# A change to a kernel

A Trainium2 kernel in raw Bass. Each change is traced through the code before it is run; then its result is given, and at the end why.

## The inputs

From the reference program:

~~~python
D_MODEL = 1024
BATCH = 1
SEQ = 512
DEPTH = 1
CHUNK = 64
Q_BLOCK = 128
GLA_HEADS = 4
GLA_DK = 128
GLA_DV = 256
GLA_RANK = 16
GLA_TAU = 16.0
GLA_QK = GLA_HEADS * GLA_DK
GLA_V = GLA_HEADS * GLA_DV
FOX_HEADS = 8
FOX_HD = 128
FOX_W = FOX_HEADS * FOX_HD
N_EXPERTS = 32
TOP_K = 4
D_FF = 1024
SWIGLU_LIMIT = 7.0
SWIGLU_ALPHA = 1.702
MOE_BLOCK = 128
LN_EPS = 1e-5
DEEPNORM_ALPHA = (2 * DEPTH) ** 0.25
DEEPNORM_BETA = (8 * DEPTH) ** -0.25
IN_SPLITS = (GLA_QK, GLA_QK, GLA_V, GLA_RANK, GLA_V, FOX_W, FOX_W, FOX_W, FOX_HEADS, D_MODEL, D_MODEL)
IN_COLS = sum(IN_SPLITS)
kernel_name = "gla_fox_gated_hybrid_moe_deepnorm"
_drawn_inputs = setup_inputs
def setup_inputs(seed: int = 0) -> dict:
    key = jax.random.key(seed)
    ks = jax.random.split(key, 24)
    L, D, E = DEPTH, D_MODEL, N_EXPERTS
    nrm = lambda k, shape: jax.random.normal(k, shape, jnp.float32)
    col_scale = np.ones((IN_COLS,), np.float32)
    off = 2 * GLA_QK
    col_scale[off:off + GLA_V] = DEEPNORM_BETA
    off = 2 * GLA_QK + GLA_V + GLA_RANK + GLA_V + 2 * FOX_W
    col_scale[off:off + FOX_W] = DEEPNORM_BETA
    w_in = nrm(ks[1], (L, D, IN_COLS)) * (D ** -0.5) * jnp.asarray(col_scale)
    return {
        "x": nrm(ks[0], (BATCH, SEQ, D)),
        "ln_in_g": 1.0 + 0.02 * nrm(ks[2], (D,)),
        "ln_in_b": 0.02 * nrm(ks[3], (D,)),
        "w_in": w_in,
        "w_gla_gate_up": nrm(ks[4], (L, GLA_RANK, GLA_QK)) * (GLA_RANK ** -0.5),
        "b_gla_gate": 1.0 + 0.5 * nrm(ks[5], (L, GLA_QK)),
        "g_gla_norm": 1.0 + 0.02 * nrm(ks[6], (L, GLA_DV)),
        "b_forget": 4.0 + 0.5 * nrm(ks[7], (L, FOX_HEADS)),
        "w_gla_proj": nrm(ks[8], (L, GLA_V, D)) * (GLA_V ** -0.5) * DEEPNORM_BETA,
        "w_fox_proj": nrm(ks[9], (L, FOX_W, D)) * (FOX_W ** -0.5) * DEEPNORM_BETA,
        "w_out": nrm(ks[10], (L, D, D)) * (D ** -0.5) * DEEPNORM_BETA,
        "ln_mix_g": 1.0 + 0.02 * nrm(ks[11], (L, D)),
        "ln_mix_b": 0.02 * nrm(ks[12], (L, D)),
        "w_router": nrm(ks[13], (L, D, E)) * (D ** -0.5),
        "b_router": 0.01 * nrm(ks[14], (L, E)),
        "w_gate_up": nrm(ks[15], (L, E, D, 2 * D_FF)) * (D ** -0.5) * DEEPNORM_BETA,
        "b_gate_up": 0.02 * nrm(ks[16], (L, E, 2 * D_FF)),
        "w_down": nrm(ks[17], (L, E, D_FF, D)) * (D_FF ** -0.5) * DEEPNORM_BETA,
        "b_down": 0.02 * nrm(ks[18], (L, E, D)),
        "ln_ffn_g": 1.0 + 0.02 * nrm(ks[19], (L, D)),
        "ln_ffn_b": 0.02 * nrm(ks[20], (L, D)),
    }
def setup_inputs(seed=0):
    import zlib
    import numpy as np
    out = dict(_drawn_inputs(seed))
    spreads = {}
    factors = {'w_gla_gate_up': 4.491,
     'g_gla_norm': 29.232,
     'b_forget': 57.112,
     'b_router': 6.92,
     'b_gate_up': 8.0,
     'b_down': 6.319,
     'ln_ffn_g': 8.042,
     'ln_ffn_b': 8.362,
     'w_fox_proj': 3.687}
    for name, (base, spread) in spreads.items():
        noise = np.random.default_rng([zlib.crc32(name.encode()), seed]).standard_normal(out[name].shape)
        drawn = base * np.exp(spread * noise) if base else spread * noise
        out[name] = __import__('jax').numpy.asarray(drawn.astype(out[name].dtype))
    for name, factor in factors.items():
        out[name] = (out[name] * factor).astype(out[name].dtype)
    return out
~~~

## The kernel

This version passes the check below. Parts that the changes do not touch are left out, as marked.

~~~python
import numpy as np
import concourse.bass as bass
from concourse import mybir
ALU = mybir.AluOpType
ACT = mybir.ActivationFunctionType
F32 = mybir.dt.float32
F32R = mybir.dt.float32r
BF16 = mybir.dt.bfloat16
I32 = mybir.dt.int32
U32 = mybir.dt.uint32
AX_X = mybir.AxisListType.X
P = 128
D = 1024
T = 512
TT = T // P
KT = D // P
# ... lines 17 to 22 left out
E = 32
# ... lines 24 to 29 left out
OVMAX = 16
# ... lines 31 to 42 left out
RAW, SPL = 4, 3
XRAW, XSPL = 6, 4
HK = KT // 2
# ... lines 46 to 57 left out
NCD = len(DENSE)
# ... lines 59 to 67 left out
GUC, DNC = KT, 4
STEPC = GUC + DNC
# ... lines 70 to 78 left out
        self.engine, self.sem, self.start, self.used = engine, sem, start, 0
# ... lines 80 to 88 left out
def build(nc, a, out):
    base = -(-nc.sbuf_base // 128) * 128
    def at(name, kb, shape, dtype=F32):
        return nc.alloc_sbuf_tensor_at(name, shape, dtype, offset=base + int(kb * 1024))
# ... lines 93 to 134 left out
    h2 = at("h2", 80, [P, TT, D])
    lnmix_g = at("lnmix_g", 160, [P, D])
    lnmix_b = at("lnmix_b", 164, [P, D])
    h2T = at("h2T", 128, [P, KT, T])
# ... lines 139 to 144 left out
    ovflag = at("ovflag", 106, [3 * E, 1])
# ... lines 146 to 164 left out
    bd = at("bd", 108, [P, D])
    row_t = at("row_t", 108, [P, D])
# ... lines 167 to 173 stand in the diff
    wlo2 = at("wlo2", 112, [P, CE], F32R)
    slots = at("slots", 124, [P, TT, P], F32R)
    slots1 = at("slots1", 126, [P, TT, P], F32R)
    xT1_hi = at("xT1_hi", 176, [P, KT, P], F32R)
    xT1_lo = at("xT1_lo", 120, [P, KT, P], F32R)
    pre = at("pre", 144, [P, 2, CE])
    xg = at("xg", 144, [P, D])
    xT_hi = at("xT_hi", 148, [P, KT, P], F32R)
    xT_lo = at("xT_lo", 152, [P, KT, P], F32R)
    gate_t = at("gate_t", 156, [P, FF])
    up_t = at("up_t", 160, [P, FF])
    act_t = at("act_t", 164, [P, FF])
    aT_hi = at("aT_hi", 168, [P, KT, P], F32R)
# ... lines 187 to 192 stand in the diff
    incl = at("incl", 193, [P, P])
    strict = at("strict", 193.5, [P, P])
# ... lines 195 to 198 left out
    w_rt = at("w_rt", 197.5, [P, KT, E])
    sm_raw = at("sm_raw", 198.5, [P, KT, RANK + FH])
    sm_hi = at("sm_hi", 199.25, [P, KT, RANK + FH], F32R)
    sm_lo = at("sm_lo", 200, [P, KT, RANK + FH], F32R)
# ... lines 203 to 233 left out
    queue = vec(4, 2)
# ... lines 235 to 241 left out
    psA = nc.alloc_psum_tensor("psA", [P, 4, 512], F32)
    psX = nc.alloc_psum_tensor("psX", [P, 4, 512], F32)
    psD, psT = psX[:, 0:2, :], psX[:, 2:4, :]
    h_dram = nc.dram_tensor("h_dram", [T, D], F32, kind="Internal").ap()
    h2_dram = nc.dram_tensor("h2_dram", [T, D], F32, kind="Internal").ap()
    list_dram = nc.dram_tensor("list_dram", [P * LE, 2], F32, kind="Internal").ap()
    acc_dram = nc.dram_tensor("acc_dram", [T, D], F32, kind="Internal").ap()
    bgu_dram = nc.dram_tensor("bgu_dram", [2, E * 2 * FF], F32R, kind="Internal").ap()
    bgu_rows = bgu_dram.rearrange("s (e c) -> s e c", e=E)
    S = nc.alloc_semaphore
# ... lines 252 to 260 left out
    h_norm, h_turned, hT_hi_s, hT_lo_s, h_out, h_back = (
# ... lines 262 to 270 stand in the diff
    ds_done, st_ready, go_done, otok_ready, go_turned, gla_out = (
# ... lines 272 to 281 left out
    pre_in = [S(f"pre_in{n}") for n in range(2)]
# ... lines 283 to 292 stand in the diff
    bd_in, gt_done, gT_ready = S("bd_in"), S("gt_done"), S("gT_ready")
# ... lines 294 to 299 left out
    gu_done, up_ev = S("gu_done"), S("up_ev")
    gate_min, silu_done, act_ready = S("gate_min"), S("silu_done"), S("act_ready")
    aturn_done, aT_hi_s, aT_lo_s = S("aturn_done"), S("aT_hi_s"), S("aT_lo_s")
# ... lines 303 to 308 stand in the diff
    none_left, match_seq = S("none_left"), S("match_seq")
# ... lines 310 to 318 left out
    def bcast(vector, n=D):
# ... lines 320 to 338 left out
    def tile_no(i, c):
        return STEPC * (i - 1) + GUC + c
    def down_used(i):
# ... lines 342 to 347 stand in the diff
        ss = c % XSPL
        return (whi[:, ss, :], wlo[:, ss, :]) if ss < SPL else (whi2[:], wlo2[:])
# ... lines 350 to 357 left out
    def logits_at(t):
        return psA[:, 2, 0:E] if t == TT - 1 else psX[:, 1, t * E:(t + 1) * E]
# ... lines 360 to 364 left out
    def _(sp):
        def load_x(t):
            sp.dma_start(xt[:, t, :], x_tiles[t]).then_inc(x_in[t], 16)
        def load_params():
# ... lines 369 to 380 left out
            sp.dma_start(bias_raw[:], a["b_gate_up"][0].rearrange("e (q c) -> (e q) c", c=512)).then_inc(bias_in, 16)
# ... lines 382 to 441 left out
        sp.wait_ge(y_out, 16 * (E - 2))
        finish(0)
        sp.wait_ge(routed, 1)
# ... lines 445 to 458 left out
    def _(pool):
# ... lines 460 to 543 left out
        def gather(tables, turned):
# ... lines 545 to 550 left out
            pool.sem_inc(gathers, 1)
            g.indirect_dma_start(xg[:], None, h2_dram, bass.IndirectOffsetOnAxis(ap=gidx[:, 0:1], axis=0),
                                 bounds_check=token_bound, oob_is_err=False).then_inc(xg_in, 16)
        def scatter(i):
            pool.wait_ge(y_ready, i + 1)
            if isinstance(i, int) and i == 0:
                pool.wait_ge(acc_out, 16 * TT)
            else:
                pool.wait_ge(y_out, 16 * i)
            pool.sem_inc(scatters, 1)
            g.indirect_dma_start(acc_dram, bass.IndirectOffsetOnAxis(ap=didx[:, 0:1], axis=0), y_t[:], None,
                                 bounds_check=token_bound, oob_is_err=False, compute_op=ALU.add).then_inc(y_out, 16)
# ... lines 563 to 568 stand in the diff
            g.dma_start(bd[32 * r:32 * (r + 1), :], a["b_down"][0]).then_inc(bd_in, 16)
        for t in range(TT):
# ... lines 571 to 574 left out
        pool.wait_ge(gu_done, 1)
        load_bgu(1)
# ... lines 577 to 579 left out
        pool.wait_ge(list_out, 16 * TT * TOPK)
        listed = list_dram.rearrange("(j a e) c -> a j e c", a=2, e=LE)
# ... lines 582 to 588 stand in the diff
            pool.wait_ge(ridx_ready, 1)
            pool.wait_ge(stage_ready, TT + t + 1)
            pool.wait_ge(y_out, 16 * (i - 1))
            g.indirect_dma_start(acc_dram, bass.IndirectOffsetOnAxis(ap=ridx[:, t:t + 1], axis=0), h2[:, t, :], None,
                                 bounds_check=token_bound, oob_is_err=False, compute_op=ALU.add).then_inc(bias_added, 16)
# ... lines 594 to 606 stand in the diff
            body(i, False)
        body(E - 2, False)
        pool.wait_ge(y_out, 16 * (E - 2))
# ... lines 610 to 624 left out
        with pool.If(count > 0):
# ... lines 626 to 628 left out
            pool.wait_ge(y_out, 16 * (E - 1))
            pool.sem_inc(scatters, 1)
            g.indirect_dma_start(acc_dram, bass.IndirectOffsetOnAxis(ap=ridx[:, 1:2], axis=0), y_t[:], None,
                                 bounds_check=token_bound, oob_is_err=False).then_inc(y_out, 16)
            with pool.Fori(0, count) as j:
                e = pool.value_load(ovtab[0:1, bass.ds(j, 1)], min_val=0, max_val=E - 1)
                gather(E + 4 + j, E + j)
                load_bgu(e)
# ... lines 637 to 641 left out
        pool.sem_inc(scatters, 1)
# ... lines 643 to 645 left out
    def _(act):
        s_ = nc.scalar
# ... lines 648 to 650 left out
        def dense_hi(c):
# ... lines 652 to 654 left out
            s_.copy(whi[:, c % SPL, :], raw[:, c % RAW, :]).then_inc(hi_ready, 1)
# ... lines 656 to 664 left out
        def x_root(t):
# ... lines 666 to 668 left out
            s_.activation(rstd[:, t:t + 1], asq[:, t:t + 1], ACT.Sqrt, bias=eps_c, scale=1.0 / D).then_inc(std_ready, 1)
        def h_hi(t):
            act.wait_ge(h_turned, t + 2)
            ps = psX[:, 2 * (t % 2):2 * (t % 2) + 2, :].rearrange("p b (k c) -> p (b k) c", k=4)
            s_.copy(hT_hi[:, :, t * P:(t + 1) * P], ps).then_inc(hT_hi_s, 1)
# ... lines 674 to 677 left out
        def row_stats(n, row, chain):
# ... lines 679 to 682 left out
            s_.activation(lstd[:, n:n + 1], lsum[:, 2 * n + 1:2 * n + 2], ACT.Sqrt, bias=eps_f,
                          scale=1.0 / D).then_inc(std_ready, 1)
        def final_stats(t, loaded, chain):
# ... lines 686 to 690 left out
            s_.activation(rstd[:, t:t + 1], asq[:, t:t + 1], ACT.Sqrt, bias=eps_f, scale=1.0 / D).then_inc(std_ready, 1)
# ... lines 692 to 698 left out
        s_.copy(lnin_g[:], psA[:, 0:2, :].rearrange("p b c -> p (b c)")).then_inc(lnin_ready, 1)
        h_hi_half(1)
        dense_hi(1)
        s_.copy(lnin_b[:], psA[:, 2:4, :].rearrange("p b c -> p (b c)")).then_inc(lnin_ready, 1)
# ... lines 703 to 711 left out
        s_.copy(sm_hi[:], sm_raw[:]).then_inc(small_hi, 1)
        act.wait_ge(bias_in, 16)
        s_.copy(bias_hi[:], bias_raw[:]).then_inc(small_hi, 1)
        def evacuate(c, half):
# ... lines 716 to 720 left out
            if kind in BY_TOKEN:
                if kind == "gv" and half == 0:
                    act.wait_ge(h_out, 16 * TT)
                for t in (2 * half, 2 * half + 1):
                    src = psA[:, t, :]
                    pair = j // 2
                    if kind == "fv":
                        ins = s_.copy(fv[:, 4 * pair:4 * pair + 4, t, :], src.rearrange("p (h c) -> p h c", h=4))
                    else:
                        ins = s_.copy({"gk": gk, "gv": gv}[kind][:, t, 512 * pair:512 * (pair + 1)], src)
                    if t % 2 == 0:
                        ins.then_inc(act_half, 1)
            else:
                i = 2 * j + half
                src = psA[:, bank, :]
# ... lines 736 to 741 left out
                elif kind == "fk":
                    ins = s_.copy(fqk[j % 2][:, 1, half, :], src)
# ... lines 744 to 748 left out
        def log_sigmoid_tail(dst, src):
            seq.link(s_.activation(dst, src, ACT.Abs))
            seq.link(s_.activation(dst, dst, ACT.Exp, scale=-1.0))
# ... lines 752 to 767 stand in the diff
                s_.copy(la_hi[:], la[:]).then_inc(la_ready, 1)
            if s in (8, 9):
# ... lines 770 to 778 left out
            if s == 11:
                act.wait_ge(tot_done, 2)
                s_.copy(decay.rearrange("p h (t j) -> p (h t) j", j=2),
# ... lines 782 to 796 left out
            if s == FSLOT:
                act.wait_ge(f_done, 1)
                s_.copy(fcum, psX[:, 0, 0:TT * FH].rearrange("p (t h) -> p t h", t=TT)).then_inc(f_evac, 1)
# ... lines 800 to 803 left out
            if 2 <= q < ATT_SLOTS + 2:
                for b, (h, t) in enumerate(attention_tiles(q - 2)):
                    act.wait_ge(at_out, 2 * (q - 2) + b + 1)
                    s_.copy(foxT[:, h, t * P:(t + 1) * P], psX[:, 2 + b, 0:P]).then_inc(at_evac, 1)
# ... lines 808 to 813 left out
            if 1 <= q < ATT_SLOTS + 1:
                for b, (h, t) in enumerate(attention_tiles(q - 1)):
                    act.wait_ge(at_turn, 2 * (q - 1) + b + 1)
                    n = P * (t + 1)
                    s_.copy(probsT[:, b, 0:n], psX[:, 2 + b, 0:n]).then_inc(at_probT, 1)
            if GRS0 <= s < GRS0 + 4:
# ... lines 820 to 823 left out
                s_.copy(gr_hi[:, pair, :], gr[:, pair, :]).then_inc(gr_hi_s, 1)
# ... lines 825 to 832 left out
        for u in range(4):
            pair = slice(2 * u, 2 * u + 2)
            s_.copy(hT_hi[:, pair, :], foxT[:, pair, :]).then_inc(fox_hi, 1)
        for c in range(NPROJ + 2, NCD):
            dense_hi(c)
        def mix_high(i):
            act.wait_ge(dve_half, 2 * (NCD - NPROJ) - KT + i + 1)
            s_.copy(mix_hi[:, i, :], mix[:, i, :]).then_inc(mix_hi_s, 1)
        for i in range(4):
            mix_high(i)
        for j in range(4):
            raw_wait(act, NCD + j)
            act.wait_ge(half_done, 2 * (NCD - SPL + j // 2 + 1))
            s_.copy(wo_high(j), raw[:, (NCD + j) % RAW, :]).then_inc(wo_hi_s, 1)
# ... lines 847 to 851 left out
        def tile_hi(slot, uses, n, c):
# ... lines 853 to 855 left out
            else:
                act.wait_ge(tile_used, n - XSPL + 1)
            s_.copy(xsplit(c)[0], xraw(slot)).then_inc(hi_ready, 1)
        def pre_hi(n):
# ... lines 860 to 864 left out
            s_.copy(xsplit(n)[0], pre[:, n, :]).then_inc(hi_ready, 1)
        def step_hi(i, c):
            tile_hi(tile_slot(c), tile_uses(i, c), tile_no(i, c), c)
        def h2_turned_out(t):
            for half in range(2):
                act.wait_ge(h2_turned, 2 * t + half + 1)
                ps = psX[:, 2 + half, :].rearrange("p (k c) -> p k c", k=4)
                s_.copy(h2T[:, 4 * half:4 * half + 4, t * P:(t + 1) * P], ps).then_inc(h2T_evac, 1)
        def logits_out(t):
# ... lines 874 to 876 left out
            s_.copy(logitsT[:], psX[:, 0, 0:P]).then_inc(lg_out, 1)
# ... lines 878 to 899 left out
        def turned_hi(done, count, dst, sem):
            act.wait_ge(done, count)
            ps = psT.rearrange("p b (k c) -> p (b k) c", k=4)
            s_.copy(dst[:], ps).then_inc(sem, 1)
# ... lines 904 to 909 stand in the diff
            s_.activation(y_t[:], psD.rearrange("p b c -> p (b c)"), ACT.Copy,
                          scale=queue[:, 0, 1:2]).then_inc(y_ready, 1)
        def y_evac(i, free, src=psD):
            act.wait_ge(tile_used, down_used(i))
# ... lines 914 to 918 left out
        s_.copy(xT_hi[:], psA[:, 0:2, :].rearrange("p b (k c) -> p (b k) c", k=4)).then_inc(xT_hi_s, 1)
# ... lines 920 to 922 left out
        s_.copy(gT[:], psX[:, 2, 0:P]).then_inc(gT_ready, 1)
        step_hi(1, 0)
        turned_hi(xt_done, 2, xT1_hi, xT_hi_s)
# ... lines 926 to 931 left out
        for c in range(XSPL + 3, STEPC):
# ... lines 933 to 938 stand in the diff
        turned_hi(aturn_done, 2, aT_hi, aT_hi_s)
# ... lines 940 to 944 left out
        def body(i):
            second = isinstance(i, int) and i == 2
            for c in range(XSPL, STEPC):
# ... lines 948 to 951 left out
                if second and c == 9:
# ... lines 953 to 958 stand in the diff
            turned_hi(aturn_done, i + 1, aT_hi, aT_hi_s)
# ... lines 960 to 962 left out
        for c in range(XSPL, STEPC):
# ... lines 964 to 970 left out
        turned_hi(aturn_done, E, xT_hi, aT_hi_s)
# ... lines 972 to 979 left out
        act.wait_ge(tile_used, down_used(E - 1))
        row_stats(1, psA[:, 0:2, :].rearrange("p b c -> p (b c)"), fin)
        act.wait_ge(last_ready, 2)
        act.wait_ge(y_out, 16 * (E - 1))
        s_.copy(y_t[:], psA[:, 0:2, :].rearrange("p b c -> p (b c)")).then_inc(y_ready, 1)
        act.wait_ge(routed, 1)
        count = act.value_load(ovtab[0:1, 2 * OVMAX:2 * OVMAX + 1], min_val=0, max_val=OVMAX)
        with act.If(count > 0):
            with act.Fori(0, count) as j:
                turned_hi(xt_done, E + 1 + j, xT_hi, xT_hi_s)
                for c in range(GUC):
                    tile_hi(c % XRAW, NMAIN // XRAW + BODY_USES * j + c // XRAW + 1, NMAIN + STEPC * j + c, c)
                silu(E + j)
                for c in range(GUC, STEPC):
                    tile_hi(c % XRAW, NMAIN // XRAW + BODY_USES * j + c // XRAW + 1, NMAIN + STEPC * j + c, c)
# ... lines 995 to 999 left out
    def _(dve):
# ... lines 1001 to 1015 left out
        def h_lo(t):
            dve.wait_ge(hT_hi_s, t + 2)
            ps = psX[:, 2 * (t % 2):2 * (t % 2) + 2, :].rearrange("p b (k c) -> p (b k) c", k=4)
            cols = slice(t * P, (t + 1) * P)
            v.tensor_tensor(hT_lo[:, :, cols], ps, hT_hi[:, :, cols].bitcast(F32), ALU.subtract).then_inc(hT_lo_s, 1)
# ... lines 1021 to 1023 left out
        def first_apply():
# ... lines 1025 to 1027 left out
            for half in range(2):
                row = xt[:, 0, 512 * half:512 * (half + 1)]
                seq.link(v.scalar_tensor_tensor(row, row, mv[:, 0, 0:1], psA[:, half, :], ALU.subtract, ALU.mult))
                v.scalar_tensor_tensor(row, row, rstd[:, 0:1], psA[:, 2 + half, :], ALU.mult, ALU.add).then_inc(h_norm, 1)
# ... lines 1032 to 1070 left out
        def hook(s):
            if s == 5:
                dve.wait_ge(la_ln, 1)
                v.scalar_tensor_tensor(la[:], psX[:], 0.0, la[:], ALU.min, ALU.subtract).then_inc(la_ready, 1)
            if s == 6:
                dve.wait_ge(la_ready, 2)
                v.tensor_tensor(la_lo[:], la[:], la_hi[:].bitcast(F32), ALU.subtract).then_inc(la_ready, 1)
# ... lines 1078 to 1083 left out
            if s == 10:
                dve.wait_ge(fl_evac, 1)
# ... lines 1086 to 1188 left out
        def pre_lo(n):
            dve.wait_ge(hi_ready, NCD + n + 1)
            hi, lo = xsplit(n)
            v.tensor_tensor(lo, pre[:, n, :], hi.bitcast(F32), ALU.subtract).then_inc(lo_ready, 1)
# ... lines 1193 to 1198 left out
        def mix_half(t, half):
            cols = slice(512 * half, 512 * (half + 1))
# ... lines 1201 to 1205 left out
        def mix_norm(t):
# ... lines 1207 to 1212 left out
            for half in range(2):
                cols = slice(512 * half, 512 * (half + 1))
# ... lines 1215 to 1223 left out
        def choose(t):
# ... lines 1225 to 1236 left out
            v.tensor_reduce(member[:, t, :], hot[:, t].rearrange("p k e -> p e k"), AX_X, ALU.add).then_inc(mem_ready, 1)
            dve.wait_ge(mem_ready, t + 1)
# ... lines 1239 to 1250 left out
        def place(t):
            seq.join()
            dve.wait_ge(pos_done, t + 1)
            seq.link(v.tensor_tensor(posm[:, t, 0:E], posb[:, t, :], psX[:, 1, P + t * E:P + (t + 1) * E], ALU.add))
            v.tensor_scalar(slots[:, t, :], iota[:, 0:P], posm[:, t, 0:1], None, ALU.is_equal).then_inc(placed, 1)
# ... lines 1256 to 1264 left out
        def tile_lo(slot, n, c):
            dve.wait_ge(hi_ready, NCD + n + 1)
            hi, lo = xsplit(c)
            v.tensor_tensor(lo, xraw(slot), hi.bitcast(F32), ALU.subtract).then_inc(lo_ready, 1)
# ... lines 1269 to 1293 left out
        slot_rows(slice(1, 2), iota[:, 0:P], slots1)
# ... lines 1295 to 1298 left out
        v.tensor_tensor(xT_lo[:], psA[:, 0:2, :].rearrange("p b (k c) -> p (b k) c", k=4), xT_hi[:].bitcast(F32),
# ... lines 1300 to 1305 left out
        v.tensor_copy(gate_s[:], gate_s[:]).then_inc(vals_ready, 1)
# ... lines 1307 to 1311 left out
        def take_table(x, chain):
            dve.wait_ge(tab_done, x + 1)
            chain.mark(v.tensor_reduce(queue[:, 3, 1:2], psD[:, 0, 2:4], AX_X, ALU.add))
            if isinstance(x, int) and x <= 1:
# ... lines 1316 to 1319 left out
            dve.wait_ge(xg_in, 16 * (x - 1))
# ... lines 1321 to 1323 left out
        def turned_lo(hi_sem, count, hi, lo, sem):
            dve.wait_ge(hi_sem, count)
            ps = psT.rearrange("p b (k c) -> p (b k) c", k=4)
            v.tensor_tensor(lo[:], ps, hi[:].bitcast(F32), ALU.subtract).then_inc(sem, 1)
# ... lines 1328 to 1334 stand in the diff
                            -LIMIT, ALU.min, ALU.max).then_inc(up_ev, 1)
        def swiglu_out(i):
            dve.wait_ge(silu_done, i + 1)
            dve.wait_ge(up_ev, i + 1)
# ... lines 1339 to 1342 left out
        slot_rows(slice(2, 3), iota[:, 0:P], slots)
# ... lines 1344 to 1349 left out
        ins.then_inc(counts_in, 1)
        step_lo(1, 0)
        turned_lo(xT_hi_s, 2, xT1_hi, xT1_lo, xT_lo_s)
        shift_queue(seq)
        step_lo(1, 1)
        swiglu_in(0)
# ... lines 1356 to 1363 left out
        def body(i, chain):
            first = isinstance(i, int) and i == 1
            if first:
                slot_rows(bass.ds(i + 2, 1), iota[:, 0:P], slots)
            step_lo(i, XSPL)
            if first:
                turned_lo(aT_hi_s, 1, aT_hi, aT_lo, aT_lo_s)
# ... lines 1371 to 1383 stand in the diff
                                    ovflag[:], ALU.is_equal, ALU.mult).then_inc(ovhot_ready, 1)
            if not first:
                dve.wait_ge(y_out, 16 * (i - 1))
                chain.mark(v.tensor_copy(didx[:], lrows[:, bass.ds(i - 1, 1)]))
                chain.mark(v.tensor_copy(queue[:, 0, 1:2], ltab[:, bass.ds(i - 1, 1), 1]))
                dve.wait_ge(xg_in, 16 * (i + 1))
                chain.join()
                v.tensor_copy(gidx[:], lrows[:, bass.ds(i + 2, 1)]).then_inc(tab_ready, 1)
# ... lines 1392 to 1398 stand in the diff
            swiglu_in(i)
            turned_lo(xT_hi_s, i + 2, xT_hi, xT_lo, xT_lo_s)
# ... lines 1401 to 1421 left out
        dve.wait_ge(y_out, 16 * (E - 2))
# ... lines 1423 to 1426 left out
        step_lo(E - 1, STEPC - 3)
# ... lines 1428 to 1442 left out
        def final_norm(base, fin):
            for t in range(TT):
# ... lines 1445 to 1447 left out
                fin.link(v.scalar_tensor_tensor(row, row, anmean[:, t:t + 1], lnffn_g[:], ALU.add, ALU.mult))
                v.scalar_tensor_tensor(row, row, rstd[:, t:t + 1], lnffn_b[:], ALU.mult, ALU.add).then_inc(fin_ready, 1)
        def row_norm(n, src, row, fin):
            dve.wait_ge(std_ready, 3 * TT + n + 1)
            fin.link(v.reciprocal(lstd[:, n:n + 1], lstd[:, n:n + 1]))
            fin.link(v.scalar_tensor_tensor(row, src, lmean[:, n:n + 1], lnffn_g[:], ALU.add, ALU.mult))
# ... lines 1454 to 1461 left out
        row_norm(1, psA[:, 0:2, :].rearrange("p b c -> p (b c)"), up_t[:], fin)
        start = seq.used
        count = dve.value_load(ovtab[0:1, 2 * OVMAX:2 * OVMAX + 1], min_val=0, max_val=OVMAX)
        with dve.If(count > 0):
            with dve.Fori(0, count) as j:
                chain = Steps(dve, dve_seq, start + (DVE_OV_LINKS + 1) * j)
                e = dve.value_load(ovtab[0:1, bass.ds(j, 1)], min_val=0, max_val=E - 1)
                first = dve.value_load(ovtab[0:1, bass.ds(j + OVMAX, 1)], min_val=P, max_val=3 * P)
                dve.wait_ge(y_out, 16 * (E + j))
                slot_rows(bass.ds(e, 1), iota[:, bass.ds(first, P)], slots)
# ... lines 1472 to 1475 left out
                v.tensor_scalar(gidx[:], psD[:, 0, 0:1], BIG, None, ALU.add).then_inc(tab_ready, 1)
# ... lines 1477 to 1483 stand in the diff
                turned_lo(aT_hi_s, E + 1 + j, aT_hi, aT_lo, aT_lo_s)
                dve.wait_ge(y_out, 16 * (E + j + 1))
                ov_used = chain.used
            dve.sem_inc(over_done, 1)
# ... lines 1488 to 1490 left out
    def _(pe):
        mm = nc.tensor.matmul
        def passes(dst, stat, mov, first, last):
            (sh, sl), (mh, ml) = stat, mov
            mm(dst, sh, mh, start=first, stop=False)
            mm(dst, sh, ml, start=False, stop=False)
            return mm(dst, sl, mh, start=False, stop=last)
        def turn(dst, src, done):
            for k in range(KT):
# ... lines 1500 to 1508 left out
        for b in range(4):
            row = slice(32 * b, 32 * b + 1)
            ins = mm(psA[:, b, :], ones[row, :], ln_rows[row, :], start=True, stop=True)
# ... lines 1512 to 1543 left out
        def chunk_half(c, half):
# ... lines 1545 to 1559 left out
            hiv = whi[:, ss, :].rearrange("p (k c) -> p k c", k=KT)
            lov = wlo[:, ss, :].rearrange("p (k c) -> p k c", k=KT)
# ... lines 1562 to 1566 left out
            else:
                dst = psA[:, bank, :]
                col = slice(half * P, (half + 1) * P)
                for k in range(KT):
                    ins = passes(dst, (hiv[:, k, col], lov[:, k, col]), (moving[0][:, k, :], moving[1][:, k, :]),
                                 k == 0, k == KT - 1)
            ins.then_inc(half_done, 1)
        def hook(s):
            if s == 3:
                pe.wait_ge(small_hi, 1)
                pe.wait_ge(small_lo, 1)
# ... lines 1578 to 1598 stand in the diff
                    mm(psX[:, t, :], suffix[:], la_hi[:, t, :], start=True, stop=False)
                    mm(psX[:, t, :], suffix[:], la_lo[:, t, :], start=False, stop=True).then_inc(suf_done, 1)
# ... lines 1601 to 1610 left out
            if GLA0 <= s < GLA0 + 3 * GH:
                h, part = divmod(s - GLA0, 3)
                if part == 0:
# ... lines 1614 to 1619 left out
                    for n in range(NCH):
                        rows = slice(CHUNK * (n % 2), CHUNK * (n % 2 + 1))
# ... lines 1622 to 1625 left out
                if part == 1:
                    pe.wait_ge(st_ready, h + 1)
                    for n in range(NCH):
                        rows = slice(CHUNK * (n % 2), CHUNK * (n % 2 + 1))
# ... lines 1630 to 1725 left out
        def turn_h2(t, half):
# ... lines 1727 to 1729 left out
            for k in range(4):
                cols = slice((4 * half + k) * P, (4 * half + k + 1) * P)
# ... lines 1732 to 1743 left out
        def turn_logits(t):
# ... lines 1745 to 1747 left out
            elif t >= 1:
                pe.wait_ge(mem_ready, t)
            if 1 <= t < TT - 1:
                pe.wait_ge(placed, t)
# ... lines 1752 to 1754 left out
        def positions(t):
            pe.wait_ge(mem_ready, t + 1)
# ... lines 1757 to 1759 left out
            mm(dst, strict[:], member[:, t, :], start=t == 0, stop=True).then_inc(pos_done, 1)
        def pick(t):
            pe.wait_ge(placed, t + 1)
            if t == 0:
                pe.wait_ge(wo_evac, 2 * (TT - 1))
            for k in range(KT):
                ins = mm(psA[:, k // 4, (k % 4) * P:(k % 4 + 1) * P], h2[:, t, k * P:(k + 1) * P],
                         slots[:, t, :].bitcast(F32), start=t == 0 and k % 4 == 0, stop=t == TT - 1 and k % 4 == 3,
                         skip_group_check=True)
# ... lines 1769 to 1772 left out
        for t in range(TT):
            if t >= 2:
                pe.wait_ge(wo_evac, 2 * (t - 1))
            for j in range(4):
                hi = wo_high(j).rearrange("p (k c) -> p k c", k=HK)
                lo = raw_lo[:, (NCD + j) % RAW, :].rearrange("p (k c) -> p k c", k=HK)
# ... lines 1779 to 1816 left out
        def table(x, e):
            if isinstance(x, int) and x == 0:
                pe.wait_ge(vals_ready, 1)
# ... lines 1820 to 1822 left out
            src = slots1 if isinstance(x, int) and x == 1 else slots
# ... lines 1824 to 1826 left out
        def overflow_counts():
# ... lines 1828 to 1846 stand in the diff
            for b in range(4):
                if after_first and b == 2:
                    pe.wait_ge(up_ev, 1)
                cols = slice(b * 512, (b + 1) * 512)
                ins = passes(psA[:, b, :], (parts[0][:, c, :], parts[1][:, c, :]), (hi[:, cols], lo[:, cols]), c == 0,
                             False)
            ins.then_inc(tile_used, 1)
        def first_tile():
            tile_ready(0)
            hi, lo = xsplit(0)
            pe.wait_ge(xT_hi_s, 1)
            for b in (2, 3, 0, 1):
                if b == 0:
                    pe.wait_ge(xT_lo_s, 1)
                cols = slice(b * 512, (b + 1) * 512)
                mm(psA[:, b, :], xT_hi[:, 0, :], hi[:, cols], start=True, stop=False)
                mm(psA[:, b, :], xT_hi[:, 0, :], lo[:, cols], start=False, stop=False)
            for b in range(4):
                ins = mm(psA[:, b, :], xT_lo[:, 0, :], hi[:, b * 512:(b + 1) * 512], start=False, stop=False)
            ins.then_inc(tile_used, 1)
        def gate_up_bias(i):
            pe.wait_ge(bgu_in, 32 * (i + 1))
            for b in range(4):
                rows = slice(32 * b, 32 * b + 2)
                ins = mm(psA[:, b, :], ones_r[rows, :], bgu[rows, :], start=False, stop=True)
            ins.then_inc(gu_done, 1)
        def down(n, c, q, dst=psD, parts=(aT_hi, aT_lo), opened=False):
            tile_ready(n)
            hi, lo = xsplit(c)
            for kk in range(2):
                k = 2 * q + kk
                for b in range(2):
                    cols = slice(kk * D + b * 512, kk * D + (b + 1) * 512)
                    ins = passes(dst[:, b, :], (parts[0][:, k, :], parts[1][:, k, :]), (hi[:, cols], lo[:, cols]),
                                 k == 0 and not opened, k == KT - 1)
            ins.then_inc(tile_used, 1)
        def gate_bias(half):
            for t in range(TT):
                rows = slice(E * t, E * (t + 1))
                mm(psX[:, t, :], gT[rows, :], bd[rows, 512 * half:512 * (half + 1)], start=True,
                   stop=True).then_inc(stage_done, 1)
        def turn_x(x):
            pe.wait_ge(xg_in, 16 * x)
# ... lines 1890 to 1898 left out
        for c in range(1, GUC):
            gate_up(c, c, (xT_hi, xT_lo))
# ... lines 1901 to 1910 left out
        gate_up_bias(0)
        pe.wait_ge(tab_ready, 2)
        table(2, 2)
        def body(i):
            first = isinstance(i, int) and i == 1
            second = isinstance(i, int) and i == 2
            split_ready(xT_hi_s, xT_lo_s, i + 1)
# ... lines 1918 to 1926 stand in the diff
                    if c == 4:
# ... lines 1928 to 1930 left out
                if c == GUC - 2:
                    if first:
# ... lines 1933 to 1940 left out
                    gate_bias(0)
# ... lines 1942 to 1948 stand in the diff
            turn_x(i + 1)
            if first:
                pe.wait_ge(tab_ready, i + 3)
                pe.wait_ge(routed, 1)
            else:
                pe.wait_ge(y_ready, i - 1)
            for q in range(DNC):
                down(tile_no(i, GUC + q), GUC + q, q)
            turn_a(i, i + 1)
        body(1)
        body(2)
# ... lines 1960 to 1973 stand in the diff
                pe.wait_ge(match_seq, 3)
                turn_a(E - 1, E - 1)
            down(tile_no(E - 1, GUC + q), GUC + q, q)
        def add_rows(stat, rows, first):
            for b in range(2):
                mm(psA[:, b, :], stat[:], rows[:, b * 512:(b + 1) * 512], start=first, stop=False)
        pe.wait_ge(up_ev, E)
# ... lines 1981 to 1983 left out
        for q in range(DNC):
            down(tile_no(E, q), q, q, psA[:, 0:2, :], (xT_hi, xT_lo), True)
# ... lines 1986 to 1989 left out
        with pe.If(count > 0):
            with pe.Fori(0, count) as j:
# ... lines 1992 to 1994 left out
                turn_x(E + j)
# ... lines 1996 to 2002 stand in the diff
                    down(NMAIN + STEPC * j + GUC + q, GUC + q, q)
    block.__exit__(None, None, None)
_INS = ['x', 'ln_in_g', 'ln_in_b', 'w_in', 'w_gla_gate_up', 'b_gla_gate', 'g_gla_norm', 'b_forget', 'w_gla_proj',
        'w_fox_proj', 'w_out', 'ln_mix_g', 'ln_mix_b', 'w_router', 'b_router', 'w_gate_up', 'b_gate_up', 'w_down',
        'b_down', 'ln_ffn_g', 'ln_ffn_b']
def kernel(**inputs):
# ... lines 2009 to 2017 left out
    out = nc.dram_tensor("out_h", (1, T, D), F32, kind="ExternalOutput").ap()
# ... lines 2019 to 2021 left out
~~~

## The check

Each version is built for the chip and then run in the instruction-level simulator with its race detector on. The run must end, and the outputs must be finite and agree with the reference within bounds. A version can fail by a data race, a semaphore race, a deadlock, NaN or inf, wrong values, a read of memory that it has not written, or a refusal by the build. The simulator fills memory that was never written with NaN and refuses most reads of bytes that still belong to an earlier tile.

## Change 1, to the kernel above

~~~diff
--- before.py
+++ after.py
@@ -167,7 +167,7 @@
     ridx = at("ridx", 191.78125, [P, TT], U32)
     match = at("match", 104, [P, P])
     tokens = at("tokens", 104.5, [P, P])
-    lnffn_g = at("lnffn_g", 120, [P, D])
+    lnffn_g = at("lnffn_g", 203, [P, D])
     lnffn_b = at("lnffn_b", 172, [P, D])
     raw2 = at("raw2", 128, [P, XRAW - RAW, CE])
     whi2 = at("whi2", 96, [P, CE], F32R)
@@ -187,6 +187,8 @@
     y_t = at("y_t", 176, [P, D])
     bgu = at("bgu", 180, [P, 512], F32R)
     aT_lo = at("aT_lo", 184, [P, KT, P], F32R)
+    bias_row = at("bias_row", 182, [P, 512])
+    bias_all = at("bias_all", 120, [P, 4, 512])
     acc = at("acc", 80, [P, TT, D])
     ident = at("ident", 192, [P, P])
     suffix = at("suffix", 192.5, [P, P], F32R)
@@ -262,9 +264,9 @@
         S("h_norm"), S("h_turned"), S("hT_hi_s"), S("hT_lo_s"), S("h_out"), S("h_back"))
     half_done = S("half_done")
     act_half, dve_half = S("act_half"), S("dve_half")
-    small_done, smT_evac = S("small_done"), S("smT_evac")
-    fl_done, fl_evac = S("fl_done"), S("fl_evac")
-    gate_pre, la_ln, la_ready = S("gate_pre"), S("la_ln"), S("la_ready")
+    smT_evac = S("smT_evac")
+    fl_evac = S("fl_evac")
+    low_product, la_ln, la_ready = S("low_product"), S("la_ln"), S("la_ready")
     suf_done, kd_exp, kd_mul = S("suf_done"), S("kd_exp"), S("kd_mul")
     tot_done, dec_ready, lsf_ln, lsf_ready = S("tot_done"), S("dec_ready"), S("lsf_ln"), S("lsf_ready")
     lsf_in = S("lsf_in")
@@ -283,10 +285,9 @@
     early_done, early_ready = S("early_done"), S("early_ready")
     blank_ready, list_blank, list_rows, list_out, ltab_in = (
         S("blank_ready"), S("list_blank"), S("list_rows"), S("list_out"), S("ltab_in"))
-    counts_in, placed, vals_ready, counts_done = S("counts_in"), S("placed"), S("vals_ready"), S("counts_done")
-    mem_ready, pos_done, flag_ready, pre_done, ovhot_ready, ovlist_done, routed = (
-        S("mem_ready"), S("pos_done"), S("flag_ready"), S("pre_done"), S("ovhot_ready"),
-        S("ovlist_done"), S("routed"))
+    counts_in, placed, vals_ready, ov_product = S("counts_in"), S("placed"), S("vals_ready"), S("ov_product")
+    mem_ready, pos_done, flag_ready, ovhot_ready, routed = (
+        S("mem_ready"), S("pos_done"), S("flag_ready"), S("ovhot_ready"), S("routed"))
     slot_ready, tab_done, tab_ready = S("slot_ready"), S("tab_done"), S("tab_ready")
     xg_in, xt_done, xT_hi_s, xT_lo_s = S("xg_in"), S("xt_done"), S("xT_hi_s"), S("xT_lo_s")
     tile_used = S("tile_used")
@@ -303,6 +304,8 @@
     y_ready, y_out = S("y_ready"), S("y_out")
     gathers, scatters = S("gathers"), S("scatters")
     bgu_in = S("bgu_in")
+    brow_in, bias_spread, seeded = S("brow_in"), S("bias_spread"), S("seeded")
+    spreads = S("spreads")
     acc_in = [S(f"acc_in{t}") for t in range(TT)]
     acc_out, last_in, last_ready, last_out = S("acc_out"), S("last_in"), S("last_ready"), S("last_out")
     fin_ready, fin_out, over_done = S("fin_ready"), S("fin_out"), S("over_done")
@@ -342,6 +345,8 @@
         if not isinstance(i, int):
             return STEPC * i + 2 * GUC + DNC
         return STEPC * i + 2 * GUC + DNC if i < E - 1 else NMAIN
+    def gu_used(i):
+        return STEPC * i + DNC
     def xraw(slot):
         return raw[:, slot, :] if slot < RAW else raw2[:, slot - RAW, :]
     def xsplit(c):
@@ -563,6 +568,18 @@
         def load_bgu(e):
             for part in range(2):
                 g.dma_start(bgu[part:P:32, :], bgu_rows[part, e, :].rearrange("(n c) -> n c", c=512)).then_inc(bgu_in, 16)
+        def load_row(e):
+            pool.wait_ge(bias_spread, 4 * (e - 2))
+            g.dma_start(bias_row[0:P:32, :], a["b_gate_up"][0][e].rearrange("(n c) -> n c", c=512)).then_inc(brow_in, 16)
+        def spread_row(e):
+            pool.wait_ge(brow_in, 16 * (e - 1))
+            if isinstance(e, int) and e == 2:
+                pool.wait_ge(gu_done, 2)
+            else:
+                pool.wait_ge(seeded, e - 2)
+            pool.sem_inc(spreads, 1)
+            for n in range(4):
+                g.partition_broadcast(bias_all[:, n, :], bias_row[32 * n:32 * n + 1, :]).then_inc(bias_spread, 1)
         load_bgu(0)
         gather(None, None)
         for r in range(TT):
@@ -582,7 +599,8 @@
         for a_ in range(2):
             g.dma_start(ltab[P // 2 * a_:P // 2 * (a_ + 1)], listed[a_]).then_inc(ltab_in, 16)
         pool.wait_ge(routed, 1)
-        pool.wait_ge(gu_done, 2)
+        g.dma_start(bias_row[0:P:32, :], a["b_gate_up"][0][2].rearrange("(n c) -> n c", c=512)).then_inc(brow_in, 16)
+        spread_row(2)
         g.dma_start(lnffn_g[:], bcast(a["ln_ffn_g"][0])).then_inc(lnffn_in, 16)
         g.dma_start(lnffn_b[:], bcast(a["ln_ffn_b"][0])).then_inc(lnffn_in, 16)
         def add_bias(t, i):
@@ -594,13 +612,14 @@
             pool.wait_ge(bias_added, 16 * (t + 1))
         def body(i, last):
             if not last:
-                pool.wait_ge(gu_done, i + 1)
-                load_bgu(i + 1)
                 if not isinstance(i, int) or i < E - 2:
+                    load_row(i + 2)
                     gather(i + 3, i + 2)
             if isinstance(i, int) and 3 <= i < 3 + TT:
                 add_bias(i - 3, i)
             scatter(i - 1)
+            if not last and (not isinstance(i, int) or i < E - 2):
+                spread_row(i + 2)
         for i in range(1, 3 + TT):
             body(i, False)
         with pool.Fori(3 + TT, E - 2) as i:
@@ -752,16 +771,16 @@
             return s_.activation(dst, dst, ACT.Ln, bias=1.0)
         def hook(s):
             if s == 3:
-                act.wait_ge(small_done, 1)
+                act.wait_ge(low_product, 1)
                 for r in range(TT):
                     rows = slice(32 * r, 32 * r + RANK + FH)
                     ins = s_.copy(smT[rows, :], psX[0:RANK + FH, 2, r * P:(r + 1) * P])
                 ins.then_inc(smT_evac, 1)
             if s == 4:
-                act.wait_ge(fl_done, 1)
+                act.wait_ge(low_product, 2)
                 s_.copy(fl[:], psX[:, :, 0:FH]).then_inc(fl_evac, 1)
             if s == 5:
-                act.wait_ge(gate_pre, 1)
+                act.wait_ge(low_product, 3)
                 log_sigmoid_tail(la[:], psX[:]).then_inc(la_ln, 1)
             if s == 6:
                 act.wait_ge(la_ready, 1)
@@ -904,6 +923,10 @@
         def silu(i):
             act.wait_ge(gate_min, i + 1)
             s_.activation(act_t[:], gate_t[:], ACT.Silu, scale=SLOPE).then_inc(silu_done, 1)
+        def seed(e):
+            act.wait_ge(up_ev, e)
+            act.wait_ge(bias_spread, 4 * (e - 1))
+            s_.copy(psA[:], bias_all[:]).then_inc(seeded, 1)
         def y_evac_over(j, free):
             act.wait_ge(tile_used, NMAIN + STEPC * j + STEPC)
             act.wait_ge(tab_ready, free)
@@ -933,6 +956,7 @@
             step_hi(1, c)
         turned_hi(xt_done, 3, xT_hi, xT_hi_s)
         silu(1)
+        seed(2)
         for c in range(XSPL):
             step_hi(2, c)
         y_evac(0, 4)
@@ -953,6 +977,7 @@
                     stage(1)
             turned_hi(xt_done, i + 2, xT_hi, xT_hi_s)
             silu(i)
+            seed(i + 1)
             for c in range(XSPL):
                 step_hi(i + 1, c)
             y_evac(i - 1, i + 3)
@@ -1328,7 +1353,15 @@
         def by_pair(tile):
             return tile.rearrange("t (q k p) -> t q k p", p=P, k=2)
         def swiglu_in(i):
-            dve.wait_ge(gu_done, i + 1)
+            if isinstance(i, int) and i < 2:
+                dve.wait_ge(gu_done, i + 1)
+            else:
+                dve.wait_ge(tile_used, gu_used(i))
+            clip(i)
+        def swiglu_in_over(j):
+            dve.wait_ge(gu_done, 3 + j)
+            clip(E + j)
+        def clip(i):
             v.tensor_scalar(by_pair(gate_t), psA[:, 0:2, :].rearrange("t b (q p k) -> t (b q) k p", p=P, k=2), LIMIT,
                             None, ALU.min).then_inc(gate_min, 1)
             v.tensor_scalar(by_pair(up_t), psA[:, 2:4, :].rearrange("t b (q p k) -> t (b q) k p", p=P, k=2), LIMIT,
@@ -1371,13 +1404,13 @@
             for c in range(XSPL + 1, XSPL + 5):
                 step_lo(i, c)
                 if first and c == XSPL + 2:
-                    dve.wait_ge(counts_done, 1)
+                    dve.wait_ge(ov_product, 1)
                     v.tensor_scalar(ovflag[:], psX[0:3 * E, 1, 0:1], ovbase[0:3 * E], None,
                                     ALU.is_gt).then_inc(flag_ready, 1)
                     dve.wait_ge(flag_ready, 1)
                     v.tensor_copy(ovpre[:], ovflag[:]).then_inc(flag_ready, 1)
                 if first and c == XSPL + 3:
-                    dve.wait_ge(pre_done, 1)
+                    dve.wait_ge(ov_product, 2)
                     v.tensor_copy(ovpre[:], psX[0:3 * E, 1, 1:2]).then_inc(ovhot_ready, 1)
                     dve.wait_ge(ovhot_ready, 1)
                     v.tensor_scalar(ovhot[:].rearrange("p (j a) -> p j a", a=2), counting(OVMAX)[0:3 * E], ovpre[:],
@@ -1392,7 +1425,7 @@
             else:
                 shift_queue(chain)
                 take_table(i + 2, chain)
-                dve.wait_ge(ovlist_done, 1)
+                dve.wait_ge(ov_product, 3)
                 v.tensor_copy(ovtab[:], psX[0:1, 1, 4:4 + 2 * OVMAX + 1]).then_inc(routed, 1)
             for c in range(XSPL + 5, STEPC):
                 step_lo(i, c)
@@ -1477,7 +1510,7 @@
                 turned_lo(xT_hi_s, E + 1 + j, xT_hi, xT_lo, xT_lo_s)
                 for c in range(GUC):
                     tile_lo(c % XRAW, NMAIN + STEPC * j + c, c)
-                swiglu_in(E + j)
+                swiglu_in_over(j)
                 swiglu_out(E + j)
                 for c in range(GUC, STEPC):
                     tile_lo(c % XRAW, NMAIN + STEPC * j + c, c)
@@ -1578,21 +1611,21 @@
                 for k in range(KT):
                     ins = passes(psX[0:RANK + FH, 2, :], (sm_hi[:, k, :], sm_lo[:, k, :]),
                                  (hT_hi[:, k, :], hT_lo[:, k, :]), k == 0, k == KT - 1)
-                ins.then_inc(small_done, 1)
+                ins.then_inc(low_product, 1)
             if s == 4:
                 pe.wait_ge(smT_evac, 1)
                 for t in range(TT):
                     rows = slice(32 * t, 32 * t + RANK + FH)
                     ins = mm(psX[:, t, 0:FH], smT[rows, :], ident[rows, 32 * t + RANK:32 * t + RANK + FH],
                              start=True, stop=True)
-                ins.then_inc(fl_done, 1)
+                ins.then_inc(low_product, 1)
             if s == 5:
                 pe.wait_ge(fl_evac, 1)
                 pe.wait_ge(params_in, 192)
                 for t in range(TT):
                     rows = slice(32 * t, 32 * (t + 1))
                     ins = mm(psX[:, t, :], smT[rows, :], w_up[rows, :], start=True, stop=True)
-                ins.then_inc(gate_pre, 1)
+                ins.then_inc(low_product, 1)
             if s in (8, 9):
                 pe.wait_ge(la_ready, 3)
                 for t in (2 * (s - 8), 2 * (s - 8) + 1):
@@ -1828,19 +1861,29 @@
             pe.wait_ge(counts_in, 1)
             for t in range(TT):
                 ins = mm(psX[0:3 * E, 1, 0:1], member3[:, t, :], ones[:, 0:1], start=t == 0, stop=t == TT - 1)
-            ins.then_inc(counts_done, 1)
+            ins.then_inc(ov_product, 1)
         def overflow_ranks():
             pe.wait_ge(flag_ready, 2)
-            mm(psX[0:3 * E, 1, 1:2], strict[0:3 * E, 0:3 * E], ovflag[:], start=True, stop=True).then_inc(pre_done, 1)
+            mm(psX[0:3 * E, 1, 1:2], strict[0:3 * E, 0:3 * E], ovflag[:], start=True, stop=True).then_inc(ov_product, 1)
         def overflow_list():
             pe.wait_ge(ovhot_ready, 2)
             mm(psX[0:1, 1, 4:4 + OVMAX], ovexp[0:3 * E], ovhot[:], start=True, stop=True)
             mm(psX[0:1, 1, 4 + OVMAX:4 + 2 * OVMAX], ovbase[0:3 * E], ovhot[:], start=True, stop=True)
             mm(psX[0:1, 1, 4 + 2 * OVMAX:5 + 2 * OVMAX], ovflag[:], ones[0:3 * E, 0:1], start=True,
-               stop=True).then_inc(ovlist_done, 1)
+               stop=True).then_inc(ov_product, 1)
         def tile_ready(n):
             pe.wait_ge(hi_ready, NCD + n + 1)
             pe.wait_ge(lo_ready, NCD + n + 1)
+        def gate_up_seeded(n, c):
+            tile_ready(n)
+            hi, lo = xsplit(c)
+            for b in range(4):
+                cols = slice(b * 512, (b + 1) * 512)
+                mm(psA[:, b, :], xT_hi[:, c, :], hi[:, cols], start=False, stop=False, skip_group_check=True)
+                mm(psA[:, b, :], xT_hi[:, c, :], lo[:, cols], start=False, stop=False, skip_group_check=True)
+                ins = mm(psA[:, b, :], xT_lo[:, c, :], hi[:, cols], start=False, stop=c == KT - 1,
+                         skip_group_check=True)
+            ins.then_inc(tile_used, 1)
         def gate_up(n, c, parts, after_first=False):
             tile_ready(n)
             hi, lo = xsplit(c)
@@ -1918,9 +1961,12 @@
             if first:
                 pe.wait_ge(gate_min, 1)
             else:
-                pe.wait_ge(up_ev, i)
+                pe.wait_ge(seeded, i - 1)
             for c in range(GUC):
-                gate_up(tile_no(i, c), c, (xT1_hi, xT1_lo) if first else (xT_hi, xT_lo), first and c == 0)
+                if first:
+                    gate_up(tile_no(i, c), c, (xT1_hi, xT1_lo), c == 0)
+                else:
+                    gate_up_seeded(tile_no(i, c), c)
                 if first:
                     if c == 2:
                         turn_a(0, 1)
@@ -1942,7 +1988,8 @@
                 if second and c == 5:
                     pe.wait_ge(stage_ready, TT)
                     gate_bias(1)
-            gate_up_bias(i)
+            if first:
+                gate_up_bias(i)
             if second:
                 pe.wait_ge(stage_ready, 2 * TT)
             split_ready(aT_hi_s, aT_lo_s, i)
@@ -1960,14 +2007,13 @@
         with pe.Fori(3, E - 1) as i:
             body(i)
         split_ready(xT_hi_s, xT_lo_s, E)
-        pe.wait_ge(up_ev, E - 1)
+        pe.wait_ge(seeded, E - 2)
         for c in range(GUC):
-            gate_up(tile_no(E - 1, c), c, (xT_hi, xT_lo))
+            gate_up_seeded(tile_no(E - 1, c), c)
             if c == 2:
                 split_ready(aT_hi_s, aT_lo_s, E - 1)
                 pe.wait_ge(match_seq, 1)
                 mm(psT[:, 0, 0:P], ones[:], tokens[:], start=True, stop=True).then_inc(match_seq, 1)
-        gate_up_bias(E - 1)
         pe.wait_ge(y_ready, E - 2)
         for q in range(DNC):
             if q == DNC - 1:
@@ -1996,7 +2042,7 @@
                 split_ready(xT_hi_s, xT_lo_s, E + 1 + j)
                 for c in range(GUC):
                     gate_up(NMAIN + STEPC * j + c, c, (xT_hi, xT_lo))
-                gate_up_bias(E + j)
+                gate_up_bias(2 + j)
                 turn_a(E + j, E + j)
                 split_ready(aT_hi_s, aT_lo_s, E + 1 + j)
                 for q in range(DNC):
~~~

### Trace

1. Hunks in order.
- `lnffn_g` moves from 120 to 203 KiB.
- New `bias_row` is at 182 (2 KiB), and `bias_all` at 120 (8 KiB).
- `low_product` replaces three semaphores and `ov_product` replaces three more. `brow_in, bias_spread, seeded, spreads` are new.
- `gu_used(i)` is new.
- Pool gains `load_row` and `spread_row`, and loses `load_bgu(i + 1)` in `body`.
- ScalarE gains `seed`, which writes all of psA.
- VectorE waits on `tile_used` from expert 2, with a separate overflow form.
- TensorE gains `gate_up_seeded` without start, drops `gate_up_bias` for experts 2 to 31, and renumbers the overflow bias to `2 + j`.

2. Space. `bias_all` covers 120 to 128: the bytes of `xT1_lo` (120-124), `slots` (124-126) and `slots1` (126-128). `wlo2` ends at 120 and `h2T` starts at 128. `bias_row` covers 182-184, between `bgu` (180-182) and `aT_lo` (184-188). `lnffn_g` covers 203-207 above base, and `sm_lo` ends at 200.75. The places of the `vec` tiles are in omitted lines, so neither the total nor an overlap at 203 can be formed. Six semaphores go and six come, so the pool is no fuller.

3. Can the first spread overwrite a live `xT1_lo` or `slots`? `spread_row(2)` waits `gu_done, 2`, which `gate_up_bias(1)` raises after all of expert 1's matmuls on `xT1_lo`. Matmuls complete in program order. `slots` is last read before the overflow by table 3. VectorE runs `take_table(i + 2, chain)` with i = 1, waiting `tab_done` 4, before it raises `routed`. Pool waits `routed, 1` ahead of the spread. `slots1` serves x = 1, earlier still. All three tenants are dead by then. In overflow `slot_rows` writes `slots` again, behind `y_out, 16 * (E + j)`; that chain follows ScalarE's later y copies, which follow seed(31).

4. Row buffer reuse. The prologue loads row 2: `brow_in` = 16, and `spread_row(2)` waits 16*(2-1) = 16. Four broadcasts bring `bias_spread` to 4. Body(1): `load_row(3)` waits 4*(3-2) = 4; `spread_row(3)` waits `brow_in` 32 and `seeded` 1. Middle, i = 10: `load_row(12)` waits 40, the count after experts 2 to 11; the spread waits 176 and `seeded` 10, the count after seed(11). Last, i = 29 in the Fori: row 31, waits 116, then 480 and 29. Body(30) skips both, since i < E - 2 is false. Only one row DMA is in flight at a time, so `brow_in` cannot be filled by a mixture. Pool cores may finish separately, yet each reader waits for the full 4 per expert.

5. Are the broadcasts legal? Source and destination are SBUF, fp32, with source partitions 0, 32, 64, 96. The DMA fills exactly those partitions through `bias_row[0:P:32, :]`, so no unwritten row is read. The Trainium skill's GPSIMD page says that engine moves data across partitions, but it does not give this instruction's start-partition rule. That remains a residual risk. The DMA is fp32 to fp32 with 2048 = 4*512 columns, the same "(n c)" order as `load_bgu`. How `bgu_dram` was filled is omitted, but `bias_raw` is loaded with plain (e q) rows.

6. Seeding order. seed(2) waits `up_ev` 2 and `bias_spread` 4; `up_ev` 2 follows both VectorE reads of psA for expert 1, because the gate clip precedes the up clip on that engine. In body(i), `seed(i + 1)` waits `up_ev` i+1 and 4*i. At i = 30 that is 31 and 120, matching 30 spreads. TensorE body(2) waits `seeded` 1, body(10) waits 9, and the tail waits 30. Is another writer in psA meanwhile? Between gate-up groups the printed down, gate_bias, turned and table outputs go to psX; banks 0-3 are free. No collision there.

7. Does a matmul without start add to a ScalarE seed? The Trainium skill's PSUM page says engine writes leave the written bits alone, and a matmul without the first flag adds only where the bit is set. `gate_up` for expert 1 writes [128, 512] in each of four banks with start at c = 0, and its later passes and `gate_up_bias(1)` clear nothing. Every column and quadrant bit is therefore set before seed(2). `gate_up_seeded` always uses start=False, and no printed start into psA falls between expert 1 and `add_rows`. Thus the nonzero seed survives for experts 2 to 31. The stop at c = KT - 1 has no effect on bits, and `skip_group_check=True` is on each matmul.

8. VectorE's new count. Expert 0 contributes 8 uses. Body(i) adds 8 gate-up and then 4 down. After body(i)'s gate-up the count is 8 + 12(i-1) + 8 = 12i + 4, which is `gu_used(i)`: 28 for i = 2, 124 for i = 10, 376 for i = 31. `tile_no(31, 7)` = 375, so 376 is exactly that tile done. Only TensorE raises it, in order. The last matmul in bank 3 carries the increment, covering banks 0-2.

9. `gu_done` and `bgu` after the change. Loads 0 and 1 give `bgu_in` 64, and `gate_up_bias(0)`, (1) raise `gu_done` to 2. Overflow j = 0: the third load gives 96, `gate_up_bias(2)` waits 32*3 = 96, `gu_done` becomes 3 and VectorE waits 3. At j = 1 the numbers are 128, 4 and 4. The protection of `bgu` at j > 0 comes from omitted gather waits, and `tab_ready` for j follows the prior trip's `y_out` wait on VectorE. A hidden wait with an E-based `gu_done` value would hang, but none is printed.

10. Is there a cycle? ScalarE's seed(i+1) in body(i) needs spread(i+1), at the end of Pool body(i-1). That needs scatter(i-2), hence y_evac(i-2) in ScalarE body(i-1), and seed(i), also there. Both are earlier. Its gather needs tables and turns from VectorE and TensorE body(i-1), which need only `seeded` i-2. At the start, Pool's spread(2) needs `routed`, raised in VectorE body(1) before `swiglu_in(1)` and fed by TensorE body(1), which needs no seed. For add_bias at i = 3, the staged rows come from ScalarE body(2), whose seed(3) comes from Pool body(1). Every dependency points backwards.

11. Merged semaphores. `low_product` is raised at s = 3, 4, 5 and waited at 1, 2, 3. `ov_product` is raised by counts, ranks and list, and waited at 1, 2, 3. Each has one producing engine, and each later product needs the previous evacuation, so no count is ambiguous. `spreads` has no printed wait and is raised just as `gathers` and `scatters` are.

12. Dropped Pool wait `gu_done, i + 1`. It guarded `bgu`, which is no longer reloaded in the loop. `gather` has its own table and turned arguments, and `scatter` waits `y_ready`. `lnffn_g` no longer sits over `xT1_lo`, and its load still follows `spread_row(2)`.

13. Weighing. No printed line yields a fault. The riskiest access is the seed into psA under unstarted matmuls; expert 1's full-bank writes and `pe.wait_ge(seeded, i - 1)` close it. The hidden layout at 203 KiB and the broadcast's source-partition rule are left. The forecast is a pass.

Verdict before the run: it passes the check (chance of passing: 77 in 100).

### Result

The version failed with a data race.

~~~text
RaceCondition: Serialization hazard (Pool instruction with Q7 core 2 reading SBUF partitions 32-47 then Pool instruction with Q7 core 0 reading SBUF partitions 32-47): the earlier instruction completes at semaphore $197 >= 48 and engine Pool has only waited for $197 >= 32 when the current instruction issues; two Q7 cores both reading, or both writing, the same 16 SBUF partitions at the same time can corrupt data and hang the Pool engine (seen on trn2 hardware). Make the Pool engine wait for the earlier instruction's completion before it issues the current one.
Earlier instruction:
I-787 :  PL DMACopy out=[dt.float32@xg_137_set:[[1024, 128], [1, 1024]]] in=[dt.float32@h2_dram_set:[[1024, 512], [1, 1024]], dt.uint32@gidx_169_set:[[1, 128], [1, 1]], R[Pool_val_511_722]] queue=qPoolDynamic mode=Copy oob_is_err=False cce_op=AluOpType.bypass single_packet=False ant_dge_precooked=False  update:S[xg_in]+=16
Current instruction:
I-796 :  PL PartitionBroadcast out=[dt.float32@bias_all_148_set+512:[[2048, 128], [1, 512]]] in=[dt.float32@bias_row_147_set+16384:[[512, 1], [1, 512]]] isa_opcode=240 verify=True op_name=PartitionBroadcast _channels=128  update:S[bias_spread]++1
~~~

## Trying a fix

The message pairs I-787, a gather into `xg` ending at `xg_in` 48, with I-796, the broadcast from `bias_row+16384`, which is partition 16384/512 = 32, so n = 1. Gathers preceding the loop account for 32, so 48 is the `gather(i + 3, i + 2)` of `body(1)`. Core 2 reads `gidx` partitions 32-47; the added `spread_row(3)` makes core 0 read them too. Pool has waited only for 32. `scatter(i - 1)`, issued between them, reads `didx` likewise and is also unawaited. Both must complete before the spread: `xg_in` 16 * (i + 2) and `y_out` 16 * i. Waiting after the scatter covers both. In reverse, `scatter(29)` follows `spread_row(31)` with no Pool wait on `bias_spread`, so each spread gets one at its end.

~~~diff
--- before.py
+++ after.py
@@ -581,4 +581,5 @@
             for n in range(4):
                 g.partition_broadcast(bias_all[:, n, :], bias_row[32 * n:32 * n + 1, :]).then_inc(bias_spread, 1)
+            pool.wait_ge(bias_spread, 4 * (e - 1))
         load_bgu(0)
         gather(None, None)
@@ -620,4 +621,6 @@
             scatter(i - 1)
             if not last and (not isinstance(i, int) or i < E - 2):
+                pool.wait_ge(xg_in, 16 * (i + 2))
+                pool.wait_ge(y_out, 16 * i)
                 spread_row(i + 2)
         for i in range(1, 3 + TT):
~~~

In `body(1)` Pool now waits for `xg_in` 48 and `y_out` 16; in `body(29)` for 496 and 464. All are raised by DMAs already issued, so no cycle arises. The four broadcasts all read with core 0, and 4 * (e - 1) is their exact total. Staged bias adds already wait for `bias_added`. A hidden fault in the seeded matmuls or the 203 KiB placement remains possible, as does register pressure in the Fori, but neither outweighs the closed hazard. Chance of passing: 82 in 100.

The patched version passed the check.

The run confirms that the waits together clear the check; the patched version was not run on a chip. The `xg_in` wait removes the reported pair. The `y_out` wait removes the same overlap with the scatter, which follows from the same rule but is in no printed message. Both give up overlap of the spread with those DMAs. The wait in `spread_row` is not proven alone: `scatter(29)` waits for `y_ready` 30, which already follows seed(31) and all its broadcasts. "Gathers preceding the loop account for 32" rests partly on left-out lines; only one is printed.

## Why change 1 failed

The deciding rule is the one that the message applies: Q7 cores count from the operand's start partition, and two cores must not both read, or both write, the same 16 partitions together. The kernel before the change has no printed `partition_broadcast`, and its printed index reads start at partition 0. A chip could be harmed too: by the message the overlap can corrupt data and hang the Pool engine, and this was seen on trn2.

The trace in hindsight. Steps 4 and 5 stopped short. Step 4 wrote "Pool cores may finish separately, yet each reader waits for the full 4 per expert", which tested broadcasts against readers of `bias_all` only. Step 5 listed "source partitions 0, 32, 64, 96" but left it as a question of operand legality. Neither compared the broadcast with the Pool instructions still in flight before it.

The printed order, `gather(i + 3, i + 2)`, `scatter(i - 1)`, `spread_row(i + 2)`, shows them. The Trainium skill's GPSIMD page warns that consecutive Pool instructions are no barrier between cores. Its example is a stale read, but the same missing barrier leaves the gather in flight when the broadcast issues.

Step 13 therefore wrongly ranked the psA seed as riskiest, and its "No printed line yields a fault" is false. The recounted waits in steps 4, 6, 8 and 9 hold, and the patched version passed with the seed logic unchanged.

To carry over. When a Pool compute instruction is added and an operand of it, or of a Pool compute instruction near it, starts above partition 0, count its Q7 cores from each operand's start. Check that Pool has waited for the completion of every earlier Pool instruction, DMA or compute, in which a different core reads the same 16 partitions that a core of this one reads, or writes the same 16 that a core of this one writes. Check the later Pool instructions against the added one in the same way.
